# A change to a kernel

A Trainium2 kernel in raw Bass. Each change is traced through the code before it is run; then its result is given, and at the end why.

## The inputs

From the reference program:

~~~python
D_MODEL = 1024
BATCH = 1
SEQ = 512
DEPTH = 2
DEC_BATCH = 1
DEC_SEQ = 64
PAST_LEN = 512
CHUNK = 64
Q_BLOCK = 128
N_AB_LAYERS = (DEPTH + 1) // 2
N_MLA_LAYERS = DEPTH // 2
HEAD_DIM = 64
FOX_HEADS = 8
SB_HEADS = 8
FOX_W = FOX_HEADS * HEAD_DIM
SB_W = SB_HEADS * HEAD_DIM
AB_IN = 3 * FOX_W + FOX_HEADS + 3 * SB_W
AB_MIX = FOX_W + SB_W
FORGET_BIAS_INIT = 3.0
MLA_HEADS = 16
QK_NOPE = 64
QK_ROPE = 32
V_DIM = 64
Q_LORA = 384
KV_LORA = 256
MLA_DOWN = Q_LORA + KV_LORA + QK_ROPE
ROPE_BASE = 10000.0
N_GROUPS = 4
EXPERTS_PER_GROUP = 8
TOP_K_IN_GROUP = 2
EXPERT_HIDDEN = 256
DEEPNORM_ALPHA = (2 * DEPTH) ** 0.25
DEEPNORM_BETA = (8 * DEPTH) ** -0.25
LN_EPS = 1e-5
RMS_EPS = 1e-6
NEG_INF = -1e30
kernel_name = 'hybrid_fox_stickbreak_mla_hmoe_stream_step'
~~~

The reference program's inputs, by name, type and shape:

~~~text
x_prompt: float32 [1, 512, 1024]
x_sample: float32 [1, 64, 1024]
cache_fox_k: float32 [1, 1, 512, 8, 64]
cache_fox_v: float32 [1, 1, 512, 8, 64]
cache_fox_logf: float32 [1, 1, 512, 8]
cache_sb_k: float32 [1, 1, 512, 8, 64]
cache_sb_v: float32 [1, 1, 512, 8, 64]
cache_mla_ckv: float32 [1, 1, 512, 256]
cache_mla_krope: float32 [1, 1, 512, 32]
ab_w_in: float32 [1, 1024, 3080]
ab_b_forget: float32 [1, 8]
ab_w_out: float32 [1, 1024, 1024]
mla_w_down: float32 [1, 1024, 672]
mla_g_q: float32 [1, 384]
mla_g_kv: float32 [1, 256]
mla_w_uq: float32 [1, 384, 1536]
mla_w_ukv: float32 [1, 256, 2048]
mla_w_out: float32 [1, 1024, 1024]
moe_w_group: float32 [2, 1024, 4]
moe_b_group: float32 [2, 4]
moe_w_router: float32 [2, 4, 1024, 8]
moe_b_router: float32 [2, 4, 8]
moe_w_gate: float32 [2, 4, 8, 1024, 256]
moe_w_up: float32 [2, 4, 8, 1024, 256]
moe_w_down: float32 [2, 4, 8, 256, 1024]
ln_g: float32 [2, 2, 1024]
ln_b: float32 [2, 2, 1024]
~~~

## The kernel

This version passes the check below. Parts that the changes do not touch are left out, as marked.

~~~python
from contextlib import ExitStack
import concourse.bass as bass
from concourse import mybir
F32 = mybir.dt.float32
F32R = mybir.dt.float32r
I32 = mybir.dt.int32
U32 = mybir.dt.uint32
ALU = mybir.AluOpType
ACT = mybir.ActivationFunctionType
AX_X = mybir.AxisListType.X
P = 128
BANK = 512
D = 1024
J = D // P
SEQ, NEW, PAST = 512, 64, 512
T = SEQ + NEW
NT = 5
TP = NT * P
ROWS = [P, P, P, P, NEW]
# ... lines 20 to 22 left out
KEY_RANGE = [(0, P), (0, 2 * P), (0, 3 * P), (0, 4 * P), (SEQ, KEYS)]
# ... lines 24 to 30 left out
GROUPS, PER_GROUP, NE = 4, 8, 32
# ... lines 32 to 44 left out
LN_EPS, RMS_EPS = 1e-5, 1e-6
# ... lines 46 to 54 left out
def hold(eng, passed, *counts):
    for sem, count in counts:
        eng.wait_ge(sem, count)
    eng.sem_inc(passed, 1)
class Steps:
    def __init__(self, eng, sem, base=0, passed=None):
        self.eng, self.sem, self.base, self.n, self.passed = eng, sem, base, 0, passed
    def then(self, ins):
        self.n += 1
        ins.then_inc(self.sem, 1)
        self.eng.wait_ge(self.sem, self.base + self.n)
        if self.passed is not None:
            self.eng.sem_inc(self.passed, 1)
# ... lines 68 to 117 left out
        self.xT = sb("xT", [P, J, TP])
# ... lines 119 to 123 left out
        self.logits = sb("logits", [P, NT, GROUPS + NE])
        self.w_latent = mix_room[:].rearrange("p (j n) -> p j n", j=J)
        self.w_latent_in = ctx.enter_context(nc.semaphore("w_latent_in"))
        self.glog = sb("glog", [P, NT, 8])
        self.tri = sb("tri", [P, P])
        self.ones = sb("ones", [P, P])
# ... lines 130 to 153 left out
    nc.tensor.matmul(dst, r32(ah), r32(bh), start=first, stop=False)
    nc.tensor.matmul(dst, r32(ah), r32(bl), start=False, stop=False)
    return nc.tensor.matmul(dst, r32(al), r32(bh), start=False, stop=last)
def banks(k, first, count):
    return k.psum[:, first:first + count, :].rearrange("p b n -> p (b n)")
class Gates:
    def __init__(self, k):
        self.k, self.nc = k, k.nc
        sem = lambda n: new_signal(k, f"g_{n}")
        flat = lambda a: a.rearrange("p j n -> p (j n)")
        room_a, room_b = flat(k.w_gu[0][0]), flat(k.w_gu[1][0])
        self.logf, self.cum, self.ones = (room_a[0:HEADS, n * KEYS:(n + 1) * KEYS] for n in range(3))
# ... lines 166 to 168 left out
        at = 2 * T
# ... lines 170 to 180 left out
        self.xt_in = [sem(f"xt_in{n}") for n in range(4)]
        self.wf_in = sem("wf_in")
        self.f_in, self.filled, self.consts, self.z_ready, self.act_step, self.dve_step = (
            sem(n) for n in ("f_in", "filled", "consts", "z_ready", "act_step", "dve_step"))
        self.cum_out, self.out, self.tok_t, self.tok_e, self.cum_ready, self.x_hi_done, self.x_lo_done = (
            sem(n) for n in ("cum_out", "out", "tok_t", "tok_e", "cum_ready", "x_hi_done", "x_lo_done"))
        self.z = banks(k, 0, 2)[0:HEADS, 0:T]
        self.trans = banks(k, 2, 1)
    def load(self, sp):
        k = self.k
        sp.dma_start(self.wf, k.w_f).then_inc(self.wf_in, 16)
        for b in range(4):
            sp.dma_start(k.xT[:, 2 * b:2 * b + 2, 0:T], k.x_t[:, 2 * b:2 * b + 2, :]).then_inc(self.xt_in[b], 16)
# ... lines 194 to 198 left out
    def store(self, sp):
        k = self.k
        sp.wait_ge(self.cum_ready, 2)
        sp.dma_start(k.cum_d, self.cum).then_inc(self.cum_out, 16)
        sp.wait_ge(self.tok_e, 4)
        sp.dma_start(k.o_logf_p.rearrange("a b (t p) h -> p (a b t) h", p=P), self.tok[:, 0:4, :]).then_inc(self.out, 16)
        sp.dma_start(k.o_logf_s.rearrange("a b t h -> (a b t) h"), self.tok[0:NEW, 4, :]).then_inc(self.out, 16)
        sp.wait_ge(self.cum_out, 16)
        sp.wait_ge(self.out, 32)
    def fill(self, pool):
# ... lines 209 to 213 left out
        for n, (dst, value) in enumerate(((k.half[:], -0.5), (self.ones, 1.0), (k.cum_tok[NEW:P, 4, :], 0.0))):
            pool.wait_ge(self.filled, n + 2)
            pool.memset(dst, value).then_inc(self.filled, 1)
        pool.wait_ge(self.filled, 5)
        n = 0
        def step(ins):
            nonlocal n
            n += 1
            ins.then_inc(self.consts, 1)
            pool.wait_ge(self.consts, n)
        step(pool.memset(k.tri[:], 1.0))
        step(pool.affine_select(out=k.tri[:], in_=k.tri[:], compare_op=ALU.is_gt, fill=0.0, base=0, pattern=[[1, P]], channel_multiplier=-1))
        step(pool.memset(k.ones[:], 1.0))
        step(pool.iota(self.iota_i, [[1, P]], base=0, channel_multiplier=0))
        step(pool.tensor_copy(k.iota[:], self.iota_i))
        step(pool.tensor_scalar(k.blocks_at[:], k.iota[:, 1:1 + MORE], float(CB), None, ALU.mult))
        step(pool.iota(self.iota_i[:, 0:NE], [[0, NE // 4], [4, 4]], base=0, channel_multiplier=0))
        step(pool.tensor_copy(k.turn_of[:], self.iota_i[:, 0:NE]))
        step(pool.iota(self.id_i, [[T, 2], [P, NT]], base=1, channel_multiplier=1))
        step(pool.tensor_copy(k.slot_id[:], self.id_i))
        step(pool.memset(k.slot_id[NEW:P, :, 4], 0.0))
        step(pool.memset(k.glog[:], -3e38))
    def products(self, pe):
        nc, k, z = self.nc, self.k, self.z
        pe.wait_ge(self.wf_in, 16)
        for j in range(J):
            if j % 2 == 0:
                pe.wait_ge(self.xt_in[j // 2], 16)
            nc.tensor.matmul(z[:, 0:SEQ], self.wf[:, j, :], k.xT[:, j, 0:SEQ], start=(j == 0), stop=(j == J - 1))
            last = nc.tensor.matmul(z[:, SEQ:T], self.wf[:, j, :], k.xT[:, j, SEQ:T], start=(j == 0), stop=(j == J - 1))
# ... lines 244 to 246 left out
    def turn(self, pe):
        pe.wait_ge(self.cum_ready, 2)
        for n, src in enumerate((self.logf, self.cum)):
            for t in range(NT):
                at = t * P if t < 4 else NEW_AT
                last = self.nc.tensor.transpose(self.trans[0:ROWS[t], (n * NT + t) * HEADS:(n * NT + t + 1) * HEADS],
                                                src[:, at:at + ROWS[t]], self.k.ident[0:HEADS, 0:HEADS])
        last.then_inc(self.tok_t, 1)
    def split_x_hi(self, act):
        for j in range(J):
            if j % 2 == 0:
                act.wait_ge(self.xt_in[j // 2], 16)
            split_hi(self.nc, self.k.x_hi[:, j, :], self.k.xT[:, j, 0:T]).then_inc(self.x_hi_done, 1)
    def logs(self, act):
        steps = Steps(act, self.act_step)
        act.wait_ge(self.z_ready, 1)
        act.wait_ge(self.f_in, 32)
        steps.then(self.nc.scalar.activation(self.t_abs, self.z, ACT.Abs, bias=self.bf))
        steps.then(self.nc.scalar.activation(self.t_exp, self.t_abs, ACT.Exp, scale=-1.0))
        self.nc.scalar.activation(self.t_ln, self.t_exp, ACT.Ln, bias=1.0).then_inc(self.act_step, 1)
    def split_x_lo(self, dve):
        for j in range(J):
            dve.wait_ge(self.x_hi_done, j + 1)
            split_lo(self.nc, self.k.x_lo[:, j, :], self.k.xT[:, j, 0:T], self.k.x_hi[:, j, :]).then_inc(self.x_lo_done, 1)
    def sums(self, dve):
        v, steps = self.nc.vector, Steps(dve, self.dve_step)
        logf, low, t_ln, cum, ones = self.logf, self.low, self.t_ln, self.cum, self.ones
# ... lines 274 to 281 left out
        v.tensor_tensor_scan(cum[:, 0:SEQ], ones[:, 0:SEQ], logf[:, 0:SEQ], 0.0, ALU.mult, ALU.add).then_inc(self.cum_ready, 1)
        v.tensor_tensor_scan(cum[:, SEQ:KEYS], ones[:, SEQ:KEYS], logf[:, SEQ:KEYS], 0.0, ALU.mult, ALU.add).then_inc(self.cum_ready, 1)
    def copy_turned(self, dve):
        dve.wait_ge(self.tok_t, 1)
        dve.wait_ge(self.filled, 5)
        for n, dst in enumerate((self.tok, self.k.cum_tok)):
            at = n * NT * HEADS
            self.nc.vector.tensor_copy(dst[:, 0:4, :], self.trans[:, at:at + 4 * HEADS].rearrange("p (t h) -> p t h", h=HEADS)).then_inc(self.tok_e, 1)
            self.nc.vector.tensor_copy(dst[0:NEW, 4, :], self.trans[0:NEW, at + 4 * HEADS:at + 5 * HEADS]).then_inc(self.tok_e, 1)
def unit_of(u):
    h, t = u % 2, u // 2
    lo, hi = KEY_RANGE[t]
# ... lines 294 to 297 left out
def attend(k, mla, m, gates=None):
# ... lines 299 to 301 left out
    with ExitStack() as c:
        sb = lambda n, s, d=F32: c.enter_context(nc.sbuf_tensor(f"{tag}_{n}", s, d))
        sem = lambda n: new_signal(k, f"{tag}_{n}")
# ... lines 305 to 340 left out
        s = {n: sem(n) for n in names.split()}
# ... lines 342 to 350 left out
        def room_free(sem, p, u):
            return (sem, UNITS * p + u - 3 if u >= 4 else UNITS * p)
# ... lines 353 to 375 left out
        with nc.Block() as block:
            @block.sync
            def _(sp):
# ... lines 379 to 387 left out
                def load_past(p, par, fox):
# ... lines 389 to 392 left out
                    if fox:
# ... lines 394 to 396 left out
                        for h in range(2):
                            sp.dma_start(cumk[par][h], k.cum_d[bass.ds(2 * fox_p + h, 1), :].to_broadcast([P, KEYS])).then_inc(s[f"cumk_in{par}"], 16)
# ... lines 399 to 446 left out
            def _(pe):
# ... lines 448 to 450 left out
                def project_ab(p, par, step):
                    n = "qkv".index(step[0])
                    if step[1] == "t":
                        banks_free(p, 4 if n == 1 else 7)
                        src = kT if n == 1 else vT
# ... lines 456 to 498 left out
                def scores(p, par, u):
                    h, t, rows, lo, width = unit_of(u)
# ... lines 501 to 608 left out
            def _(act):
# ... lines 610 to 613 left out
                copy = lambda dst, src, scale=1.0: nc.scalar.activation(dst, src, ACT.Copy, scale=scale)
                def copy_out(p, par, step):
# ... lines 616 to 631 left out
                    else:
                        b = int(step[1]) if step[1] != "t" else 0
                        at = slice(b * HT, (b + 1) * HT)
                        def q():
                            hi = q_hi[par]
                            copy(r32(hi[0][0:HD, at]), halves[0:HD, b, :], HD ** -0.5).then_inc(s["q_hi_done"], 1)
# ... lines 638 to 648 left out
                def twice(p, par):
# ... lines 650 to 652 left out
                    copy(r32(hi[1][0:HD, :]), hi[1][HD:P, :]).then_inc(s["q_twice"], 1)
                def keys(p, par):
                    hold(act, passed, (s["proj_dve"], STEPS * p + 4))
                    copy(r32(k_both[par][0][0:HD, 0:T]), kT[0:HD, :]).then_inc(s["k_hi_done"], 1)
                    copy(r32(k_both[par][1][HD:P, 0:T]), kT[HD:P, :]).then_inc(s["k_hi_done"], 1)
                def split(p, par, n):
                    used = STEPS * (p - 1) + (4, 7)[n] if n < 2 else STEPS * p + 2
                    waits = [] if isinstance(p, int) and p == 0 and n < 2 else [(s["projected"], used)]
                    hold(act, passed, (s[f"w{n}_in"], 16 * (p + 1)), *waits)
                    split_hi(nc, w_hi[(par + n) % 2][:], wp[n][:]).then_inc(s[f"hi{n}"], 1)
                def split_past(p, par):
                    hold(act, passed, (s["kp_in"], 16 * (p + 1)))
                    copy(r32(k_both[par][0][0:HD, PAST_AT:]), k_past[0:HD, :])
                    copy(r32(k_both[par][1][HD:P, PAST_AT:]), k_past[HD:P, :]).then_inc(s["kp_hi"], 1)
# ... lines 667 to 716 left out
            def _(dve):
                v = nc.vector
                if mla:
                    v.memset(q_tok[NEW:P, 4, :, :], 0.0).then_inc(s["zeroed"], 1)
# ... lines 721 to 726 left out
                for a in range(2):
                    v.memset(v_all[a][NEW:P, 8, :], 0.0).then_inc(s["zeroed"], 1)
# ... lines 729 to 732 left out
                def rotate(p):
# ... lines 734 to 736 left out
                    both = lambda a: a.unsqueeze(2).to_broadcast([P, NT, 2, half])
# ... lines 738 to 744 left out
                def copy_out(p, par, step):
# ... lines 746 to 767 left out
                    else:
                        b = int(step[1]) if step[1] != "t" else 0
                        at = slice(b * HT, (b + 1) * HT)
                        def q():
                            hi, lo = q_hi[par], q_lo[par]
# ... lines 773 to 790 left out
                def split(p, par, n):
                    hold(dve, passed, (s[f"hi{n}"], p + 1))
                    split_lo(nc, w_lo[(par + n) % 2][:], wp[n][:], w_hi[(par + n) % 2][:]).then_inc(s[f"lo{n}"], 1)
                def split_past(p, par):
                    hold(dve, passed, (s["kp_hi"], p + 1))
                    both = k_both[par]
                    split_lo(nc, both[0][HD:P, PAST_AT:], k_past[0:HD, :], both[0][0:HD, PAST_AT:])
                    split_lo(nc, both[1][0:HD, PAST_AT:], k_past[HD:P, :], both[1][HD:P, PAST_AT:]).then_inc(s["kp_lo"], 1)
                def keys(p, par):
                    both = k_both[par]
# ... lines 801 to 803 left out
                    split_lo(nc, both[1][0:HD, 0:T], kT[HD:P, :], both[1][HD:P, 0:T]).then_inc(s["k_lo_done"], 1)
                def logits(p, u, kind):
# ... lines 806 to 878 left out
            if not mla:
                @block.gpsimd
                def _(pool):
# ... lines 882 to 884 left out
                    def decay(p, par, u):
                        h, t, rows, lo, width = unit_of(u)
# ... lines 887 to 896 left out
                    def cut(p, u, room, src, fill, done):
                        _, t, rows, _, width = unit_of(u)
                        hold(pool, passed, (s[src], UNITS * p + u + 1))
# ... lines 900 to 912 left out
    row, at = k.w_gate_up[layer, bass.ds(expert, 1)].rearrange("a p n -> p (a n)"), 0
# ... lines 914 to 933 left out
class MixOut:
    def __init__(self, k, c, tag, layer, r):
        self.k, self.nc, self.layer, self.r = k, k.nc, layer, r
        sb = lambda n, s, d=F32: c.enter_context(k.nc.sbuf_tensor(f"{tag}_{n}", s, d))
        sem = lambda n: new_signal(k, f"{tag}_{n}")
# ... lines 939 to 944 left out
        at = 2 * D
        self.wr = small[:, at:at + J * (GROUPS + NE)].rearrange("p (j n) -> p j n", j=J)
        at += J * (GROUPS + NE)
        self.br = small[:, at:at + GROUPS + NE]
        self.stats, self.mv = sb("stats", [P, 2, 2, 6]), sb("mv", [P, 2, 4])
        self.neg_g, self.gate, self.gap, self.e_gap, self.den = (sb(n, [P, NT]) for n in "neg_g gate gap e_gap den".split())
        self.e_of, self.turn_f, self.rank, self.place = (sb(n, [P, 2, NT]) for n in "e_of turn_f rank place".split())
# ... lines 952 to 959 stand in the diff
        self.gmax_done, self.gap_done, self.gexp_done, self.egap_done, self.hot_done, self.ranked, self.listed, self.lists_done, self.tokens_ready = (
            sem(n) for n in "gmax_done gap_done gexp_done egap_done hot_done ranked listed lists_done tokens_ready".split())
        self.mixT = k.mix[:, :, :].rearrange("p t d -> p (t d)").rearrange("p (j q) -> p j q", j=J)
        self.xtr = banks(k, 2, 2)
        self.y = lambda t: banks(k, 4 + 2 * (t % 2), 2)
        self.lg = banks(k, 0, 1)
        self.cum = banks(k, 1, 1)[:, 0:(NT + 1) * NE]
        self.lists = banks(k, 0, 1)[0:CB, 256:256 + NE]
    def lend(self, xgT, hidT, row):
        flat = xgT.rearrange("p s j q -> p (s j q)")
        n = 2 * NT * CB
        self.hot_p = flat[:, 0:n].rearrange("p (c t q) -> p c t q", c=2, t=NT)
        self.hot_s = flat[:, n:n + 2 * NT * NE].rearrange("p (c t e) -> p c t e", c=2, t=NT)
        self.both = hidT.rearrange("p s j q -> p (s j q)")[:, 0:(NT + 1) * NE].rearrange("p (t e) -> p t e", t=NT + 1)
        at = 0
# ... lines 975 to 981 left out
        self.g_of, self.pen, self.elog = cut(NT), eights(cut(GROUPS * NT)), eights(cut(NE * NT))
        self.exp_g, self.eq = eights(cut(GROUPS * NT)), eights(cut(NE * NT))
        self.junk = cut(2 * NT * NE).rearrange("p (c t e) -> p c t e", c=2, t=NT)
    def sync(self, sp):
        k, layer = self.k, self.layer
        if layer == 0:
            sp.dma_start(k.x[:, 0:4, :], k.x_rows[0:SEQ, :].rearrange("(t p) d -> p t d", p=P)).then_inc(self.p_in, 16)
            sp.dma_start(k.x[0:NEW, 4, :], k.x_rows[SEQ:T, :]).then_inc(self.p_in, 16)
        sp.dma_start(self.g, k.ln_g[layer, 0:1, :].to_broadcast([P, D])).then_inc(self.p_in, 16)
        sp.dma_start(self.b, k.ln_b[layer, 0:1, :].to_broadcast([P, D])).then_inc(self.p_in, 16)
        sp.dma_start(self.wr, k.w_r[layer]).then_inc(self.p_in, 16)
        sp.dma_start(self.br, k.b_r[layer:layer + 1, :].to_broadcast([P, GROUPS + NE])).then_inc(self.p_in, 16)
        sp.wait_ge(self.w_lo_done, 2 * J)
        prefetch_gate_up(k, sp, layer, [0, 1])
        sp.wait_ge(self.y_ready, NT)
# ... lines 997 to 1000 left out
        sp.wait_ge(self.logit_done, NT)
        prefetch_gate_up(k, sp, layer, [5])
        prefetch_down(k, sp, layer, [4, 5])
    def tensor(self, pe):
        k, nc = self.k, self.nc
        def out_proj(t, first, last):
            if first == 0:
                pe.wait_ge(self.mixT_act, t + 1)
                pe.wait_ge(self.mixT_dve, t + 1)
                if t >= 2:
                    pe.wait_ge(self.y_read, t - 1)
            for n in range(first, last):
# ... lines 1013 to 1016 left out
                done = split_matmul(nc, self.y(t)[0:ROWS[t], h * BANK:(h + 1) * BANK], (part(self.mix_hi), part(self.mix_lo)),
                                    (self.w_hi[h][:, j, :], self.w_lo[h][:, j, :]), j == 0, j == J - 1)
            if last == 2 * J:
                done.then_inc(self.y_ready, 1)
        def turn_x(t):
            pe.wait_ge(self.x_ready, t + 1)
            if t:
                pe.wait_ge(self.xt_copied, t)
            for j in range(J):
                last = nc.tensor.transpose(self.xtr[:, j * P:j * P + ROWS[t]], k.x[0:ROWS[t], t, j * P:(j + 1) * P],
# ... lines 1027 to 1053 stand in the diff
            pe.wait_ge(self.listed, n + 1)
            for t in range(a, b):
                for c_ in range(2):
                    last = nc.tensor.matmul(self.lists, self.hot_p[0:ROWS[t], c_, t, :], self.hot_s[0:ROWS[t], c_, t, :],
                                            start=(t == 0 and c_ == 0), stop=(t == NT - 1 and c_ == 1))
            if b == NT:
                last.then_inc(self.lists_done, 1)
        for t in range(NT):
            out_proj(t, 0, 4)
            if t >= 2:
                logits(t - 2)
# ... lines 1065 to 1076 stand in the diff
        def copy(t, width):
            act.wait_ge(self.xt_ready, t + 1)
            nc.scalar.activation(k.xT[:, 0:width, t * P:t * P + ROWS[t]],
                                 self.xtr[:, 0:width * P].rearrange("p (j q) -> p j q", q=P)[:, :, 0:ROWS[t]],
                                 ACT.Copy).then_inc(self.xt_copied, 1)
        def copy_mix(t):
            if t >= 2:
                act.wait_ge(self.y_ready, t - 1)
            split_hi(nc, self.mix_hi[:, t % 2, :, 0:ROWS[t]], self.mixT[:, :, t * P:t * P + ROWS[t]]).then_inc(self.mixT_act, 1)
        def store(t):
            act.wait_ge(self.x_ready, t + 1)
# ... lines 1088 to 1092 left out
            for j in range(J):
                split_hi(nc, self.w_hi[h][:, j, :], self.w[h][:, j, :]).then_inc(self.w_hi_done, 1)
        for t in range(NT):
            if t + 2 < NT:
                copy_mix(t + 2)
            if t >= 1:
# ... lines 1099 to 1105 stand in the diff
                                        accum_out=self.gate[:, t:t + 1])
        last.then_inc(self.gexp_done, 1)
        act.wait_ge(self.gap_done, len(ROUTED))
        nc.scalar.activation(self.e_gap[:], self.gap[:], ACT.Exp).then_inc(self.egap_done, 1)
        nc.scalar.preload_act_table(ACT.Silu)
    def vector(self, dve):
        k, nc, v = self.k, self.nc, self.nc.vector
        steps = self.steps = Steps(dve, self.steps_s)
        e_of, rank, place, turn_f, flag, held = self.e_of, self.rank, self.place, self.turn_f, self.flag, self.held
        def copy_mix(t):
            dve.wait_ge(self.mixT_act, t + 1)
            if t >= 2:
                dve.wait_ge(self.y_ready, t - 1)
            split_lo(nc, self.mix_lo[:, t % 2, :, 0:ROWS[t]], self.mixT[:, :, t * P:t * P + ROWS[t]],
                     self.mix_hi[:, t % 2, :, 0:ROWS[t]]).then_inc(self.mixT_dve, 1)
        def add_norm(t):
            dve.wait_ge(self.y_ready, t + 1)
            x = k.x[0:ROWS[t], t, :]
            steps.then(v.scalar_tensor_tensor(x, x, ALPHA, self.y(t)[0:ROWS[t], :], ALU.mult, ALU.add))
# ... lines 1125 to 1132 stand in the diff
            for t in tiles:
                last = v.max(self.top_g[:, t, :], k.glog[:, t, :])
            steps.then(last)
            for t in tiles:
                last = v.max_index(self.idx_g[:, t, :], self.top_g[:, t, :], k.glog[:, t, :])
            steps.then(last)
            steps.then(v.tensor_copy(self.g_of[:, a:b], self.idx_g[:, a:b, 0]))
            for t in tiles:
                last = v.tensor_scalar(self.pen[:, t, :], k.iota[:, 0:GROUPS], self.g_of[:, t:t + 1], -1e30, ALU.not_equal, ALU.mult)
            steps.then(last)
            for t in tiles:
                last = v.tensor_tensor(self.elog[:, t, :].rearrange("p (g e) -> p g e", e=PER_GROUP),
                                       k.logits[:, t, GROUPS:].rearrange("p (g e) -> p g e", e=PER_GROUP),
                                       self.pen[:, t, :].unsqueeze(2).to_broadcast([P, GROUPS, PER_GROUP]), ALU.add)
            steps.then(last)
            for t in tiles:
                last = v.max(self.top_e[:, t, :], self.elog[:, t, :])
            steps.then(last)
            for t in tiles:
                last = v.max_index(self.idx_e[:, t, :], self.top_e[:, t, :], self.elog[:, t, :])
            steps.then(last)
            steps.then(v.tensor_copy(e_of[:, :, a:b].rearrange("p c t -> p t c"), self.idx_e[:, a:b, 0:2]))
            for t in tiles:
                last = v.tensor_scalar(self.eq[:, t, :], k.iota[:, 0:NE], e_of[:, 1, t:t + 1], None, ALU.is_equal)
            steps.then(last)
            for t in tiles:
                n = ROWS[t]
                last = v.scalar_tensor_tensor(self.both[0:n, t, :], k.iota[0:n, 0:NE], e_of[0:n, 0, t:t + 1], self.eq[0:n, t, :],
                                              ALU.is_equal, ALU.add)
            if last_tiles:
                last.then_inc(self.hot_done, 1)
            for t in tiles:
                v.tensor_scalar(self.neg_g[:, t:t + 1], self.top_g[:, t, 0:1], -1.0, None, ALU.mult).then_inc(self.gmax_done, 1)
            last = v.tensor_tensor(self.gap[:, a:b], self.top_e[:, a:b, 1], self.top_e[:, a:b, 0], ALU.subtract)
            if last_tiles:
                last.then_inc(self.gap_done, 1)
            for t in tiles:
                for c_ in range(2):
                    last = v.scalar_tensor_tensor(self.junk[:, c_, t, :], k.iota[:, 0:NE], e_of[:, c_, t:t + 1], k.turn_of[:],
                                                  ALU.is_equal, ALU.mult, accum_out=turn_f[:, c_, t:t + 1])
            steps.then(last)
        def seat(n):
            a, b = ROUTED[n]
            tiles = range(a, b)
            dve.wait_ge(self.ranked, n + 1)
            for t in tiles:
                for c_ in range(2):
                    last = v.scalar_tensor_tensor(self.junk[:, c_, t, :], k.iota[:, 0:NE], e_of[:, c_, t:t + 1],
                                                  self.cum[:, t * NE:(t + 1) * NE], ALU.is_equal, ALU.mult, accum_out=rank[:, c_, t:t + 1])
            steps.then(last)
            part = lambda x: x[:, :, a:b]
            v.scalar_tensor_tensor(part(held), part(rank), float(CB), part(k.slot_id), ALU.is_lt, ALU.mult)
# ... lines 1185 to 1191 stand in the diff
            last.then_inc(self.listed, 1)
        copy_mix(0)
        copy_mix(1)
        for h in range(2):
            for j in range(J):
                dve.wait_ge(self.w_hi_done, h * J + j + 1)
                split_lo(nc, self.w_lo[h][:, j, :], self.w[h][:, j, :], self.w_hi[h][:, j, :]).then_inc(self.w_lo_done, 1)
        dve.wait_ge(self.p_in, self.n_p)
        for t in range(NT):
            if t + 2 < NT:
                copy_mix(t + 2)
            if t >= 2:
                add_bias(t - 2)
            if t == NT - 1:
                dve.wait_ge(self.blank, 2)
# ... lines 1207 to 1220 stand in the diff
        steps.then(v.tensor_copy(self.count[:], self.cum[:, NT * NE:(NT + 1) * NE]))
    def gpsimd(self, pool):
        k = self.k
        pool.memset(k.xT[:, :, T:TP], 0.0).then_inc(self.pad, 1)
# ... lines 1225 to 1231 stand in the diff
    steps.then(v.tensor_scalar(tok, found, T + 0.5, -float(T), ALU.is_ge, ALU.mult))
    steps.then(v.tensor_tensor(tok, tok, far, ALU.add))
    v.scalar_tensor_tensor(tokens, found, -1.0, tok, ALU.add, ALU.add)
    v.scalar_tensor_tensor(slots, found, -1.0, far, ALU.add, ALU.add).then_inc(ready, 1)
def norm_tile(k, dve, steps, t, g, b, stats, mv, var_done, inv_done, x_ready, read=None):
    nc = k.nc
    r = ROWS[t]
    x = k.x[0:r, t, :]
    for h in range(2):
        last = nc.vector.bn_stats(stats[0:r, t % 2, h, :], x[:, h * BANK:(h + 1) * BANK])
# ... lines 1242 to 1255 stand in the diff
    def __init__(self, k, c, tag, r, m):
        self.k, self.nc, self.r, self.m = k, k.nc, r, m
        sb = lambda n, s, d=F32: c.enter_context(k.nc.sbuf_tensor(f"{tag}_{n}", s, d))
        self.nx = NB_TAB - NE
        self.extra, self.xend, self.xbase = (sb(n, [P, NE]) for n in "extra xend xbase".split())
        self.over, self.base = sb("over", [P, 2, NT]), sb("base", [P, 2, NT])
        self.room = sb("room", [P, 2 * 2 * (CB + self.nx)])
        self.far, self.tok, self.lst = (sb(n, [CB, self.nx]) for n in "far tok lst".split())
        self.hot_done, self.turned, self.ready, self.listed = (new_signal(k, f"{tag}_{n}") for n in "hot turned ready listed".split())
# ... lines 1265 to 1267 left out
        v, m, steps = self.nc.vector, self.m, self.m.steps
# ... lines 1269 to 1276 left out
    def counts(self, dve):
        k, v, steps = self.k, self.nc.vector, self.m.steps
        above = self.room[:, 0:NE * MORE].rearrange("p (e n) -> p e n", e=NE)
        steps.then(v.tensor_tensor(above, self.m.count[:].unsqueeze(2).to_broadcast([P, NE, MORE]),
                                   k.blocks_at[:].unsqueeze(1).to_broadcast([P, NE, MORE]), ALU.is_gt))
        steps.then(v.tensor_reduce(self.extra[:], above, AX_X, ALU.add))
        steps.then(v.tensor_tensor_scan(self.xend[:], k.ones[:, 0:NE], self.extra[:], float(NE), ALU.mult, ALU.add))
        steps.then(v.tensor_tensor(self.xbase[:], self.xend[:], self.extra[:], ALU.subtract))
    def bases(self, dve):
        k, v, m, steps = self.k, self.nc.vector, self.m, self.m.steps
# ... lines 1287 to 1293 left out
        steps.then(v.tensor_tensor(above, m.rank[:].rearrange("p c t -> p (c t)").unsqueeze(2).to_broadcast([P, 2 * NT, MORE]),
                                   k.blocks_at[:].unsqueeze(1).to_broadcast([P, 2 * NT, MORE]), ALU.is_ge))
        steps.then(v.tensor_reduce(self.over[:].rearrange("p c t -> p (c t)"), above, AX_X, ALU.add))
    def places(self, dve):
        v, m, steps, base, over = self.nc.vector, self.m, self.m.steps, self.base, self.over
# ... lines 1299 to 1307 left out
        k, v, steps, nx, r = self.k, self.nc.vector, self.m.steps, self.nx, self.r
# ... lines 1309 to 1311 left out
        at = nx * NE
        tab_f, at = row[:, at:at + NB_TAB], at + NB_TAB
        ended, at = row[:, at:at + nx // TRIP], at + nx // TRIP
# ... lines 1315 to 1325 left out
    def hot(self, dve, t):
# ... lines 1327 to 1331 left out
        last.then_inc(self.hot_done, 1)
    def turn(self, pe, t, bank):
        n = ROWS[t]
        pe.wait_ge(self.hot_done, t + 1)
# ... lines 1336 to 1349 left out
def mixture(k, tag, layer, r, combined):
    nc, passed = k.nc, k.passed
    with ExitStack() as c:
        lend_places(k, c, layer)
        sb = lambda n, s, d=F32: c.enter_context(nc.sbuf_tensor(f"{tag}_{n}", s, d))
        sem = lambda n: new_signal(k, f"{tag}_{n}")
# ... lines 1356 to 1368 left out
        x_in = [sem(f"x_in{n}") for n in range(XRING)]
        x_used = [sem(f"x_used{n}") for n in range(XRING)]
        gu_used = [sem(f"gu_used{n}") for n in range(DEEP)]
        y_out = [sem(f"y_out{n}") for n in range(YRING)]
        dn_used = [sem(f"dn_used{n}") for n in range(DEEP)]
        cleared = sem("cleared")
        xgT_ready, silu_ready, hid_ready, hid_turned, hidT_ready, y_act, y_dve, xi_done, yi_done = (
            sem(n) for n in "xgT_ready silu_ready hid_ready hid_turned hidT_ready y_act y_dve xi_done yi_done".split())
        gu = lambda s: banks(k, s, 1)
        y = lambda s: banks(k, 2 + s, 1)
        xtr = lambda s: banks(k, 4 + s, 1)
# ... lines 1380 to 1391 left out
        def since(sem, count):
            return [(sem, count)] if not isinstance(count, int) or count > 0 else []
# ... lines 1394 to 1402 left out
        rows_out = sem("rows_out")
    with ExitStack() as c:
        after = combined(c)
        with nc.Block() as block:
            @block.sync
            def _(sp):
# ... lines 1409 to 1432 left out
                sp.dma_start(r["g"], k.ln_g[layer, 1:2, :].to_broadcast([P, D])).then_inc(r["g_in"], 16)
                sp.dma_start(r["b"], k.ln_b[layer, 1:2, :].to_broadcast([P, D])).then_inc(r["g_in"], 16)
# ... lines 1435 to 1437 left out
            def _(pool):
# ... lines 1439 to 1461 left out
                pool.wait_ge(m.blank, 2)
# ... lines 1463 to 1522 left out
                def step(block, before, after):
                    up(*block, 0)
                    if before:
                        turn_hid(*before)
                    up(*block, 1)
                    if after:
                        turn_x(*after)
                    if before:
                        down(*before)
                    b = block[0]
                    if isinstance(b, int) and b - AT_LISTS in range(NT):
                        x.turn(pe, b - AT_LISTS, htr((b + 1) % 2))
# ... lines 1535 to 1540 left out
            def _(act):
# ... lines 1542 to 1546 left out
                def out(b, s, trip):
                    n, held = place(b, s, trip, YRING)
                    hold(act, passed, done(dn_used, b, s, trip, DEEP), *since(y_out[n], 16 * (held - 1)))
                    nc.scalar.activation(yo[n][:, 0:BANK], y(s)[0:CB, :], ACT.Copy).then_inc(y_act, 1)
                def step(block, before, after):
                    gate(*block)
                    if before:
                        out(*before)
                    t = block[0]
                    if isinstance(t, int) and t - 1 in range(NT):
                        tile = k.x[0:ROWS[t - 1], t - 1, :]
                        nc.scalar.activation(tile, tile, ACT.Copy, scale=ALPHA)
# ... lines 1559 to 1561 left out
            def _(dve):
                m.vector(dve)
                def copy_x(b, s, trip):
                    hold(dve, passed, done(x_used, b, s, trip, XRING))
                    nc.vector.tensor_copy(xgT[:, s, :, :].rearrange("p j q -> p (j q)"), xtr(s)).then_inc(xgT_ready, 1)
# ... lines 1567 to 1572 left out
                def out(b, s, trip):
                    n, held = place(b, s, trip, YRING)
                    hold(dve, passed, done(dn_used, b, s, trip, DEEP), *since(y_out[n], 16 * (held - 1)))
                    nc.vector.tensor_copy(yo[n][:, BANK:D], y(s)[CB:P, :]).then_inc(y_dve, 1)
                def step(block, before, after):
                    if before:
                        copy_h(*before)
                    if after:
                        copy_x(*after)
                    b = block[0] if isinstance(block[0], int) else FIRST
                    if b - AT_LISTS - 1 in range(NT):
                        x.take(dve, b - AT_LISTS - 1, htr(b % 2))
                    hidden(*block)
                    if before:
                        out(*before)
                    if b == 3:
                        x.weights(dve)
                    if b == 4:
                        x.counts(dve)
                    if b == 5:
                        x.bases(dve)
                    if b == 6:
                        x.places(dve)
                    if b == 7:
                        x.table(dve)
                    if b - AT_LISTS + 1 in range(NT):
                        x.hot(dve, b - AT_LISTS + 1)
                    if b == AT_LISTS + NT + 1:
                        x.lists(dve)
# ... lines 1602 to 1606 left out
def combine(k, c, tag, r, m=None):
# ... lines 1608 to 1610 left out
    sem = lambda n: new_signal(k, f"{tag}_{n}")
# ... lines 1612 to 1614 left out
    y_in = [[sem(f"y_in{c_}{t}") for t in range(NT)] for c_ in range(2)]
    steps_s, centre, centred, squares, inv, inv_step, x_ready, out_sem = (
        sem(n) for n in "step centre centred squares inv inv_step x_ready out".split())
    if m is not None:
# ... lines 1619 to 1624 left out
        xt_ready, xt_act, p_in, past_in, z_ready, squared, mean_done, inv_done, normed, turned, turned_q, turned_k, rot_step, filled = (
            sem(n) for n in ("xt_ready xt_act p_in past_in z_ready squared mean_done inv_done normed turned turned_q turned_k "
                             "rot_step filled").split())
        xtr = banks(k, 0, 2)
        z = lambda t: banks(k, 2 + 2 * (t % 2), 2)
        tr = banks(k, 6, 2)
    def sync(sp):
# ... lines 1632 to 1641 left out
        if m is None:
            for t in range(NT):
                sp.wait_ge(x_ready, t + 1)
                dst = k.o_y_p[0, t * P:(t + 1) * P, :] if t < 4 else k.o_y_s[0, :, :]
                sp.dma_start(dst, k.x[0:ROWS[t], t, :]).then_inc(out_sem, 16)
            sp.wait_ge(out_sem, 16 * NT)
            return
        sp.dma_start(gains[:, 0:Q_LORA], k.g_q.to_broadcast([P, Q_LORA])).then_inc(p_in, 16)
        sp.dma_start(gains[:, Q_LORA:], k.g_kv.to_broadcast([P, KV_LORA])).then_inc(p_in, 16)
        sp.dma_start(m["cos"][:], k.cos).then_inc(p_in, 16)
        sp.dma_start(m["sin"][:], k.sin).then_inc(p_in, 16)
# ... lines 1653 to 1659 left out
        sp.dma_start(k.o_ckv_s.rearrange("a b t c -> (a b t) c"), ckv[0:NEW, 4, :]).then_inc(m["latents_out"], 16)
        sp.dma_start(k.o_kr_p.rearrange("a b (t p) c -> p (a b t) c", p=P), kr[:, 0:4, :]).then_inc(m["latents_out"], 16)
        sp.dma_start(k.o_kr_s.rearrange("a b t c -> (a b t) c"), kr[0:NEW, 4, :]).then_inc(m["latents_out"], 16)
        sp.wait_ge(past_in, 80)
    def vector(dve):
        v = nc.vector
        steps = Steps(dve, steps_s)
# ... lines 1667 to 1678 left out
        def scale(t):
# ... lines 1680 to 1682 left out
            v.scalar_tensor_tensor(k.x[0:rows, t, :], ys[t][0:rows, 1, :], sums[0:rows, t, 3:4], b[0:rows, :], ALU.mult, ALU.add).then_inc(x_ready, 1)
# ... lines 1684 to 1691 left out
        def norm(t):
            rows = ROWS[t]
            if t == 0:
                dve.wait_ge(p_in, 64)
# ... lines 1696 to 1708 left out
            dve.wait_ge(inv_done, t + 1)
# ... lines 1710 to 1735 left out
    def gpsimd(pool):
        def inverse(t):
            rows = ROWS[t]
            pool.wait_ge(squares, t + 1)
            pool.tensor_scalar(sums[0:rows, t, 2:3], sums[0:rows, t, 2:3], 1.0 / D, LN_EPS, ALU.mult, ALU.add).then_inc(inv_step, 1)
            pool.wait_ge(inv_step, t + 1)
# ... lines 1742 to 1746 left out
        def inverse_latent(t):
            rows = ROWS[t]
            pool.wait_ge(mean_done, 2 * (t + 1))
            pool.tensor_tensor(ms[0:rows, t, 2:4], ms[0:rows, t, 0:2], k.half[0:rows, 0:1].to_broadcast([rows, 2]), ALU.pow).then_inc(inv_done, 1)
# ... lines 1751 to 1761 left out
    def scalar(act):
# ... lines 1763 to 1771 left out
        def copy_x(t):
            rows = ROWS[t]
            act.wait_ge(xt_ready, t + 1)
# ... lines 1775 to 1803 left out
    def tensor(pe):
        if m is None:
            return
        def turn_x(t):
            pe.wait_ge(x_ready, t + 1)
# ... lines 1809 to 1812 left out
            last.then_inc(xt_ready, 1)
# ... lines 1814 to 1825 left out
        def turn(t):
# ... lines 1827 to 1835 left out
            nc.tensor.transpose(tr[0:ROPE, BANK + 2 * P:BANK + 2 * P + rows], kr[0:rows, t, :], k.ident[0:rows, 0:rows]).then_inc(turned, 1)
# ... lines 1837 to 1901 left out
def _laid_out(np, a):
# ... lines 1903 to 1908 left out
    tiles = [by_feature(w_in[:, starts[3 * side + n] + p * P:starts[3 * side + n] + (p + 1) * P]).reshape(P, J * P)
# ... lines 1910 to 1956 left out
~~~

## The check

Each version is built for the chip and then run in the instruction-level simulator with its race detector on. The run must end, and the outputs must be finite and agree with the reference within bounds. A version can fail by a data race, a semaphore race, a deadlock, NaN or inf, wrong values, a read of memory that it has not written, or a refusal by the build. The simulator fills memory that was never written with NaN and refuses most reads of bytes that still belong to an earlier tile. The race detector takes semaphore waits and drains, with what follows from them, as order. Queue order serves between TensorE's matmuls and transposes, except in the row-tile case below; on another engine it does not order a compute instruction's write after an earlier compute instruction's read, whatever the distance. It also counts as data races, when nothing orders them, two engines on one PSUM bank and 32-partition quadrant, reads included; two matmuls from different row tiles of one tiling mode into one bank and quadrant; and two Pool instructions in which different Q7 cores both read or both write the same 16 partitions, the cores being counted from each operand's start partition. A wait on an engine's compute instruction covers its earlier compute instructions. Most reads of SBUF or PSUM bytes last written under another tensor's name are refused, padding included.

## Change 1, to the kernel above

~~~diff
--- before.py
+++ after.py
@@ -952,8 +952,8 @@
         self.flag, self.held = sb("flag", [P, 2, NT]), sb("held", [P, 2, NT])
         self.count = sb("count", [P, NE])
         self.lst, self.far, self.tok = (sb(n, [CB, NE]) for n in "lst far tok".split())
-        self.p_in, self.mixT_act, self.mixT_dve, self.y_ready, self.y_read, self.steps_s, self.var_done, self.inv_done, self.x_ready = (
-            sem(n) for n in "p_in mixT_act mixT_dve y_ready y_read step var_done inv_done x_ready".split())
+        self.p_in, self.mixT_act, self.mixT_dve, self.y_ready, self.y_read, self.steps_s, self.var_done, self.inv_step, self.inv_done, self.x_ready = (
+            sem(n) for n in "p_in mixT_act mixT_dve y_ready y_read step var_done inv_step inv_done x_ready".split())
         self.xt_ready, self.xt_copied, self.logit_mm, self.logit_done, self.out_sem = (
             sem(n) for n in "xt_ready xt_copied logit_mm logit_done out".split())
         self.pad, self.blank, self.w_hi_done, self.w_lo_done = (sem(n) for n in "pad blank w_hi_done w_lo_done".split())
@@ -1027,27 +1027,37 @@
                                            k.ident[0:ROWS[t], 0:ROWS[t]])
             last.then_inc(self.xt_ready, 1)
         def logits(t):
-            pe.wait_ge(self.xt_copied, t + 1 if t < NT - 1 else NT + 1)
+            pe.wait_ge(self.xt_copied, t + 1)
             if t == 0:
                 pe.wait_ge(self.pad, 1)
                 pe.wait_ge(self.p_in, self.n_p)
             else:
                 pe.wait_ge(self.logit_done, t)
             for j in range(J):
-                last = nc.tensor.matmul(self.lg[:, 0:GROUPS + NE], k.xT[:, j, t * P:(t + 1) * P], self.wr[:, j, :],
+                last = nc.tensor.matmul(self.lg[0:ROWS[t], 0:GROUPS + NE], k.xT[:, j, t * P:t * P + ROWS[t]], self.wr[:, j, :],
                                         start=(j == 0), stop=(j == J - 1))
             last.then_inc(self.logit_mm, 1)
-        def ranks(n):
-            a, b = ROUTED[n]
-            b = b if b < NT else NT + 1
-            pe.wait_ge(self.hot_done, n + 1)
+        def rank_cols(t, at):
+            return self.both[:, t:t + 1, :].to_broadcast([P, NT + 1 - at, NE]), self.cum[:, at * NE:].rearrange("p (t e) -> p t e", e=NE)
+        def ranks_first():
+            a, b = ROUTED[0]
+            pe.wait_ge(self.hot_done, 1)
+            pe.wait_ge(self.blank, 1)
             flat = lambda lo, hi: self.both[:, lo:hi, :].rearrange("p t e -> p (t e)")
-            if a == 0:
-                pe.wait_ge(self.blank, 2)
-            nc.tensor.matmul(self.cum[:, a * NE:b * NE], k.tri[:], flat(a, b), start=True, stop=False)
+            nc.tensor.matmul(self.cum[:, 0:b * NE], k.tri[:], flat(0, b), start=True, stop=False)
             for d in range(1, b):
-                lo = max(0, a - d)
-                last = nc.tensor.matmul(self.cum[:, (lo + d) * NE:b * NE], k.ones[:], flat(lo, b - d), start=False, stop=(d == b - 1))
+                nc.tensor.matmul(self.cum[:, d * NE:b * NE], k.ones[:], flat(0, b - d), start=False, stop=(d == b - 1))
+            for t in range(b):
+                src, dst = rank_cols(t, b)
+                last = nc.tensor.matmul(dst, k.ones[:], src, start=(t == 0), stop=False)
+            last.then_inc(self.ranked, 1)
+        def ranks_last():
+            a, b = ROUTED[1]
+            pe.wait_ge(self.hot_done, 2)
+            nc.tensor.matmul(self.cum[:, a * NE:b * NE], k.tri[:], self.both[:, a:b, :].rearrange("p t e -> p (t e)"), start=False, stop=False)
+            for t in range(a, b):
+                src, dst = rank_cols(t, t + 1)
+                last = nc.tensor.matmul(dst, k.ones[:], src, start=False, stop=(t == b - 1))
             last.then_inc(self.ranked, 1)
         def own_lists(n):
             a, b = ROUTED[n]
@@ -1065,12 +1075,12 @@
             out_proj(t, 4, 2 * J)
             if t >= 1:
                 turn_x(t - 1)
+        ranks_first()
         logits(NT - 2)
-        ranks(0)
         turn_x(NT - 1)
         logits(NT - 1)
-        ranks(1)
         own_lists(0)
+        ranks_last()
         own_lists(1)
     def scalar(self, act):
         k, nc = self.k, self.nc
@@ -1099,7 +1109,7 @@
                 store(t - 1)
                 copy(t - 1, J)
         store(NT - 1)
-        copy(NT - 1, J // 2)
+        copy(NT - 1, J)
         act.wait_ge(self.gmax_done, NT)
         for t in range(NT):
             last = nc.scalar.activation(self.exp_g[:, t, :], k.glog[:, t, 0:GROUPS], ACT.Exp, bias=self.neg_g[:, t:t + 1],
@@ -1125,8 +1135,9 @@
             norm_tile(k, dve, steps, t, self.g, self.b, self.stats, self.mv, self.var_done, self.inv_done, self.x_ready, read=self.y_read)
         def add_bias(t):
             dve.wait_ge(self.logit_mm, t + 1)
-            v.tensor_tensor(k.glog[:, t, 0:GROUPS], self.lg[:, 0:GROUPS], self.br[:, 0:GROUPS], ALU.add)
-            v.tensor_tensor(k.logits[:, t, :], self.lg[:, 0:GROUPS + NE], self.br, ALU.add).then_inc(self.logit_done, 1)
+            n = ROWS[t]
+            v.tensor_tensor(k.glog[0:n, t, 0:GROUPS], self.lg[0:n, 0:GROUPS], self.br[0:n, 0:GROUPS], ALU.add)
+            v.tensor_tensor(k.logits[0:n, t, :], self.lg[0:n, 0:GROUPS + NE], self.br[0:n, :], ALU.add).then_inc(self.logit_done, 1)
         def choose(tiles, last_tiles):
             a, b = tiles[0], tiles[-1] + 1
             dve.wait_ge(self.logit_done, b)
@@ -1185,7 +1196,8 @@
             steps.then(v.tensor_tensor(part(place), part(rank), part(turn_f), ALU.add))
             steps.then(v.tensor_scalar(part(flag), part(place), float(CB), -float(CB), ALU.is_ge, ALU.mult))
             steps.then(v.tensor_tensor(part(place), part(place), part(flag), ALU.add))
-            for t in tiles:
+        def mark(n):
+            for t in range(*ROUTED[n]):
                 for c_ in range(2):
                     v.tensor_scalar(self.hot_p[:, c_, t, :], k.iota[:, 0:CB], place[:, c_, t:t + 1], None, ALU.is_equal)
                     last = v.tensor_scalar(self.hot_s[:, c_, t, :], k.iota[:, 0:NE], e_of[:, c_, t:t + 1], held[:, c_, t:t + 1], ALU.is_equal, ALU.mult)
@@ -1207,14 +1219,12 @@
                 choose(range(*ROUTED[0]), True)
             add_norm(t)
         add_bias(NT - 2)
-        dve.wait_ge(self.xt_ready, NT)
-        v.tensor_copy(k.xT[:, 4:8, (NT - 1) * P:(NT - 1) * P + NEW],
-                      self.xtr[:, BANK:].rearrange("p (j q) -> p j q", q=P)[:, :, 0:NEW]).then_inc(self.xt_copied, 1)
-        choose([NT - 2], False)
         seat(0)
+        mark(0)
         add_bias(NT - 1)
-        choose([NT - 1], True)
+        choose(range(*ROUTED[1]), True)
         seat(1)
+        mark(1)
         lst, far, tok, lists = self.lst, self.far, self.tok, self.lists
         dve.wait_ge(self.lists_done, 1)
         row_lists(v, steps, lists, far[:], tok[:], self.r["tokens"][:, 0:NE], self.r["slots"][:, 0:NE], self.tokens_ready)
@@ -1225,7 +1235,7 @@
         pool.memset(self.mixT[:, :, T:TP], 0.0).then_inc(self.blank, 1)
         pool.memset(self.both, 0.0).then_inc(self.blank, 1)
         for t in range(NT):
-            inverse_std(k, pool, t, self.mv, self.var_done, self.inv_done)
+            inverse_std(k, pool, t, self.mv, self.var_done, self.inv_step, self.inv_done)
 ROUTED = [(0, 3), (3, NT)]
 def row_lists(v, steps, found, far, tok, tokens, slots, ready):
     v.tensor_scalar(far, found, 0.5, FAR, ALU.is_lt, ALU.mult)
@@ -1242,14 +1252,16 @@
         if read is not None and h == 0:
             last.then_inc(read, 1)
     steps.then(last)
-    steps.then(nc.vector.bn_aggr(mv[0:r, t % 2, 0:2], stats[0:r, t % 2, :, :].rearrange("p a b -> p (a b)")))
-    nc.vector.tensor_scalar(mv[0:r, t % 2, 2:3], mv[0:r, t % 2, 1:2], LN_EPS, None, ALU.add).then_inc(var_done, 1)
+    nc.vector.bn_aggr(mv[0:r, t % 2, 0:2], stats[0:r, t % 2, :, :].rearrange("p a b -> p (a b)")).then_inc(var_done, 1)
+    dve.wait_ge(var_done, t + 1)
     steps.then(nc.vector.scalar_tensor_tensor(x, x, mv[0:r, t % 2, 0:1], g[0:r, :], ALU.subtract, ALU.mult))
     dve.wait_ge(inv_done, t + 1)
     nc.vector.scalar_tensor_tensor(x, x, mv[0:r, t % 2, 3:4], b[0:r, :], ALU.mult, ALU.add).then_inc(x_ready, 1)
-def inverse_std(k, pool, t, mv, var_done, inv_done):
+def inverse_std(k, pool, t, mv, var_done, inv_step, inv_done):
     r = ROWS[t]
     pool.wait_ge(var_done, t + 1)
+    pool.tensor_scalar(mv[0:r, t % 2, 2:3], mv[0:r, t % 2, 1:2], LN_EPS, None, ALU.add).then_inc(inv_step, 1)
+    pool.wait_ge(inv_step, t + 1)
     pool.tensor_tensor(mv[0:r, t % 2, 3:4], mv[0:r, t % 2, 2:3], k.half[0:r, :], ALU.pow).then_inc(inv_done, 1)
 AT_LISTS = 9
 class Extra:
~~~

### Trace

1. Hunks in order.
- Semaphore list: `inv_step` is added.
- PE `logits`: it waits `xt_copied` t+1 and writes only `self.lg[0:ROWS[t], ...]`.
- `ranks` splits into `ranks_first` (waits `hot_done` 1, `blank` 1) and `ranks_last` (waits `hot_done` 2), both on `self.cum`, bank 1.
- PE tail: `ranks_first`, `logits(3)`, `turn_x(4)`, `logits(4)`, `own_lists(0)`, `ranks_last`, `own_lists(1)`.
- ACT copies all J blocks of tile 4.
- `add_bias` writes only ROWS[t] rows of `k.glog` and `k.logits`.
- `seat` loses its marking loop to `mark(n)`.
- DVE tail: no xT copy, `seat(0)`, `mark(0)`, `add_bias(4)`, `choose([3,4])`, `seat(1)`, `mark(1)`.
- `norm_tile` and `inverse_std`: the eps add moves to Pool.

2. Norm path. Does DVE use the mean safely? `bn_aggr` increments `var_done`, then `dve.wait_ge(var_done, t + 1)` precedes the subtract. Pool waits the same count, writes `mv[...2:3]`, increments `inv_step`, waits t+1, then does the pow and increments `inv_done`. Slot t%2 is reused at t+2. DVE has by then waited `inv_done` t+1, which covers both Pool operations. The final add reading column 3 of tile t is covered before Pool rewrites that slot, since DVE waits on its own steps in tile t+1 and in t+2's `bn_stats`. Operands are SBUF only, so Pool may take them. Order holds here.

3. `xt_copied`. ACT increments once per tile, 1 to 5; `logits(4)` waits 5 and `turn_x(t)` waits t. Both halves of tile 4 now come from the one ACT instruction with `copy(NT - 1, J)`. The removed DVE increment has no waiter left, since count NT+1 is gone.

4. `blank` falls from 2 to 1. The second increment is the memset of `self.both`. Could PE read `both` before it? DVE performs `dve.wait_ge(self.blank, 2)` at t == 4, before `choose(range(0,3), True)`, which increments `hot_done`. PE waits `hot_done` 1, so both memsets precede by that chain. Both increments have landed before the wait at 1, so nothing ambiguous remains.

5. Rank arithmetic, b = 3. The tri matmul writes columns 0:96 with start. d=1 adds `both` 0:2 at 32:96, and d=2 adds `both` 0:1 at 64:96. Then t=0,1,2 broadcast into columns 96:192 (3 tiles of 32), with start at t=0. That start clears the bits of the whole bank (the Trainium skill's PSUM page: bits, not data), and columns 0:96 are already final, so they stand. `ranks_last` adds tri·both[3:5] at 96:160, bits set, so it accumulates. t=3 goes to 128:192 and t=4 to 160:192. Tile 4 gets tiles 0 to 2, then 3, then tri of 4. Column block 5 gets every tile. The sums are right.

6. Is bank 1 shared in time? `seat(0)` reads columns 0:96 after `ranked` 1. `ranks_last` writes the bank only after `hot_done` 2, which DVE raises in `choose([3,4])`, after `seat(0)` whose steps it waited on. `seat(1)` waits `ranked` 2. That bank is kept apart.

7. Bank 0 holds two things: `self.lg = banks(k, 0, 1)` and `self.lists = banks(k, 0, 1)[0:CB, 256:256 + NE]`. What separates the list matmuls from DVE's read of `lg`? In the old order `ranks(1)` stood before `own_lists(0)`. Its wait on `hot_done` 2 implied DVE had passed `add_bias(4)`, since `choose([4], True)` waits `logit_done` 5. The new order puts `own_lists(0)` directly after `logits(4)`.
- PE: `logits(4)` waits `xt_copied` 5 and `logit_done` 4, writes `lg`, and increments `logit_mm` to 5. Then `pe.wait_ge(self.listed, 1)`, then six matmuls into `self.lists` (t=0..2, c=0,1).
- DVE: `seat(0)`, `mark(0)` increments `listed` to 1, then `add_bias(4)` waits `logit_mm` 5 and reads `self.lg[0:64, ...]` twice, and only afterwards increments `logit_done` to 5.
`listed` 1 is raised before `add_bias(4)` in DVE's queue, so it says nothing about those reads. PE waits `logit_done` 5 nowhere before the list matmuls; the sole later DVE wait is in `ranks_last`, after them.

8. Do partitions overlap? `lists` starts at partition 0, and `lg` for tile 4 covers 0 to 63. Quadrant 0 of bank 0 is shared whatever CB is. Disjoint columns do not help: the Trainium skill's PSUM page says to guard by bank and quadrant, and that a TensorE write beside a VectorE read there collides. The check counts it as a data race. Both sides are released by about the same event, the end of `logits(4)`, so overlap is likely as well as unordered.

9. Rows 64 to 127 of tile 4. Who writes `k.logits[64:128, 4, :]` now? `add_bias(4)` stops at n=64. `choose` still reads `k.logits[:, t, GROUPS:]` on all P rows into `elog`. `k.glog` has `pool.memset(k.glog[:], -3e38)`, so its padding is written. No printed line writes the padding of `k.logits`; lines 209 to 213 of `fill`, with two `filled` increments, are left out and might. On the printed lines this is a read of unwritten bytes, NaN-filled, in `choose([3,4])`, which follows `add_bias(4)` on DVE.

10. Remaining: `hot_done` is raised once per `choose` with True, giving 1 and 2. `gmax_done` reaches 3+2 = 5 = NT. `gap_done` reaches 2 = len(ROUTED). `listed` reaches 2 and `ranked` 2. No cycle: `ranks_first` needs only tiles 0 to 2, and `choose(0..2)` comes before `add_norm(4)` on DVE. `turn_x(4)` waits `x_ready` 5, which needs no PE work past `out_proj(4)`.

11. Weighing. Two faults stand. The unordered bank 0 access, `own_lists(0)` against `add_bias(4)`, rests wholly on printed lines, is unordered on every schedule, and comes before the `choose` read of the padding. The padding read is second and depends on omitted lines. The forecast is a data race on PSUM bank 0, with an unwritten read as the alternative report.

Verdict before the run: it fails with a data race (chance of passing: 4 in 100).

### Result

The version read memory that it had not written, or went out of bounds.

~~~text
RuntimeError: Attempt to read data for sbuf tensor logits (id: 11) accessed memory that's partially uninitialized
~~~

## Trying a fix

Step 9 found it: tensor `logits` is "partially uninitialized" because nothing writes `k.logits[64:128, 4, :]`, which `choose` reads. A repair must write those rows before `choose`; DVE can, ahead of `logit_done`. Step 7's bank 0 race stands too, so PE must wait `logit_done` 5.

~~~diff
--- before.py
+++ after.py
@@ -1080,4 +1080,5 @@
         turn_x(NT - 1)
         logits(NT - 1)
+        pe.wait_ge(self.logit_done, NT)
         own_lists(0)
         ranks_last()
@@ -1203,4 +1204,5 @@
                     last = v.tensor_scalar(self.hot_s[:, c_, t, :], k.iota[:, 0:NE], e_of[:, c_, t:t + 1], held[:, c_, t:t + 1], ALU.is_equal, ALU.mult)
             last.then_inc(self.listed, 1)
+        v.memset(k.logits[NEW:P, NT - 1, :], 0.0)
         copy_mix(0)
         copy_mix(1)
~~~

The memset covers the 64 padding rows, and `choose` waits `logit_done` 5, raised later on DVE. Zeros stay finite, and `slot_id` of zero keeps those rows out of the lists. No counter changes. The new PE wait needs only `logit_mm` 5, already issued, so no cycle arises. The remaining risk is a fault hidden until now, such as the start flag on `self.cum` or a left-out reader of the padding. Chance of passing: 84 in 100.

The patched version passed the check.

The run confirms that the patched version passes; it was not run on a chip. The memset cures the unwritten read. The PE wait closes the bank 0 race of step 7, but no run tested it alone. Moving `own_lists(0)` behind `ranks_last` would also order the list matmuls after `add_bias(4)`, so the wait is not the only repair. "needs only `logit_mm` 5" is false: `seat(0)` also needs `ranked` 1, issued earlier. "A repair must write those rows" is too strict: narrowing the reads to the valid rows, here and in what follows from them, would also avoid the unwritten bytes.

## Why change 1 failed

The deciding rule is the check's refusal of unwritten bytes. Before the change the old `add_bias` protected these rows: it wrote `k.logits[:, t, :]` on all 128 partitions, from a matmul over an xT whose tail Pool zeroes. That the `elog` add is the refused instruction is likely, since the message names no instruction.

On a chip the read would return stale bytes. The vector page gives each partition its own lane, and the printed cross-partition consumers exclude these rows: `both[0:n]`, `hot_p[0:ROWS[t]]`, `n = ROWS[t]` in `Extra.turn`. Harm from this read is therefore unlikely, but some consumers in `Extra` are not printed, and it was not run.

The trace in hindsight. Step 9 reached the real cause, down to the tile and the partitions, and named the likely reading instruction. Step 11 went wrong in the weighing: it called the `choose` read "second" because it "depends on omitted lines", as if unseen fill lines might initialise `k.logits`. The printed code spoke against that: the old `add_bias` wrote every row of every tile, so the passing kernel had no need of such a fill. Step 11 also assumed that the earlier access is the one reported first, which nothing printed establishes. Step 7 is wrong that `ranks_last` holds the sole later DVE wait: `own_lists(1)` also waits `listed` 2, which comes after the first list matmuls as well.

The race of steps 7 and 8 stands on the code. The PSUM page makes such an overlap a collision on the chip; whether the detector would have reported it alone was not run.

To carry over. When a producer is narrowed from all 128 partitions to the valid rows, list every reader that still takes the full partition range and find an earlier write for the remaining rows of each tensor separately, or narrow the reader too; the fill of `glog` says nothing about `logits`.
